# A change to a kernel

A Trainium2 kernel in raw Bass. Each change is traced through the code before it is run; then its result is given, and at the end why.

## The inputs

From the reference program:

~~~python
D_MODEL = 1024
BATCH = 1
SEQ = 128
DEPTH = 2
DEC_BATCH = 1
DEC_SEQ = 512
PAST_LEN = 128
GRID_W = 64
HEAD_DIM = 64
MLA_HEADS = 6
MLA_Q_LORA = 256
MLA_KV_LORA = 128
MLA_NOPE = 64
MLA_ROPE = 32
MLA_V = 64
NA_HEADS = 4
NA_WIN_ROWS = 8
NA_WIN_COLS = 16
GQA_HEADS = 6
GQA_KV_HEADS = 2
MIX_W = MLA_HEADS * MLA_V + NA_HEADS * HEAD_DIM + GQA_HEADS * HEAD_DIM
D_FF = -(-8 * D_MODEL // (3 * 256)) * 256
ROPE_THETA = 10000.0
Q_BLOCK = 128
EPS = 1e-6
NEG_INF = -1e30
OFF_CKV = MLA_Q_LORA
OFF_KROPE = OFF_CKV + MLA_KV_LORA
OFF_NA = OFF_KROPE + MLA_ROPE
OFF_GQA = OFF_NA + 3 * NA_HEADS * HEAD_DIM
OFF_GK = OFF_GQA + GQA_HEADS * HEAD_DIM
OFF_GV = OFF_GK + GQA_KV_HEADS * HEAD_DIM
IN_COLS = OFF_GV + GQA_KV_HEADS * HEAD_DIM
kernel_name = 'hybrid_mla_natten_gqa_diffusion_step'
~~~

The reference program's inputs, by name, type and shape:

~~~text
x_prompt: float32 [1, 128, 1024]
x_sample: float32 [1, 512, 1024]
cache_mla_ckv: float32 [1, 2, 128, 128]
cache_mla_krope: float32 [1, 2, 128, 32]
cache_na_k: float32 [1, 2, 128, 4, 64]
cache_na_v: float32 [1, 2, 128, 4, 64]
cache_gqa_k: float32 [1, 2, 128, 2, 64]
cache_gqa_v: float32 [1, 2, 128, 2, 64]
c: float32 [1, 1024]
c_ctx: float32 [1024]
w_ada: float32 [2, 1024, 6144]
b_ada: float32 [2, 6144]
norm_mix_g: float32 [2, 1024]
norm_ffn_g: float32 [2, 1024]
w_in: float32 [2, 1024, 1824]
mla_q_norm_g: float32 [2, 256]
mla_kv_norm_g: float32 [2, 128]
w_q_up: float32 [2, 256, 576]
w_kv_up: float32 [2, 128, 768]
na_rpb: float32 [2, 4, 15, 31]
gqa_q_norm_g: float32 [2, 64]
gqa_k_norm_g: float32 [2, 64]
w_out: float32 [2, 1024, 1024]
w_gate: float32 [2, 1024, 2816]
w_up: float32 [2, 1024, 2816]
w_down: float32 [2, 2816, 1024]
final_norm_g: float32 [1024]
~~~

## The kernel

This version passes the check below. Parts that the changes do not touch are left out, as marked.

~~~python
from contextlib import ExitStack
import concourse.bass as bass
from concourse import mybir
F32 = mybir.dt.float32
F32R = mybir.dt.float32r
ALU = mybir.AluOpType
ACT = mybir.ActivationFunctionType
AX = mybir.AxisListType
P = 128
DM = 1024
KD = DM // P
LAT, CTX, T = 512, 128, 640
HALF = T // 2
NT = T // P
# ... lines 15 to 17 left out
OFF_CKV, OFF_KR, OFF_G = 256, 384, 416
G_K = OFF_G + 384
G_V = OFF_G + 512
# ... lines 21 to 23 left out
G_CHUNKS = 4
IC = 6
ICW = IN_COLS // IC
QW = 576
# ... lines 28 to 40 left out
KEYS = 768
# ... lines 42 to 44 left out
HEADS = [("na", h) for h in range(4)] + [("mla", h) for h in range(6)] + [("gqa", h) for h in range(6)]
# ... lines 46 to 58 left out
def key_slot(g):
    kind, h = HEADS[g]
    return (h // 3, h % 3 == 0) if kind == "gqa" else (g % 2, True)
def prep_steps(g):
    kind, h = HEADS[g]
    if kind == "mla":
        s = [("Qa", g), ("Ka", g), ("QKb", g)]
        if h < 2:
            s.append(("Kpe", g))
        return s
    return [("Ka", g), ("Qa", g), ("Qb", g)] if key_slot(g)[1] else [("Qa", g), ("Qb", g)]
def schedule():
    def before_bank7(g):
        steps = [("BM", g)] if HEADS[g][0] == "na" else []
        return steps + [("C", g)]
    slots = 5 * NH + 7
    extra = [[] for _ in range(2 * slots)]
    def spread(steps, first, count):
        for n, st in enumerate(steps):
            extra[2 * first + n * 2 * count // len(steps)].append(st)
    for g in range(NH):
        at = [0, 5, 7, 8] if g % 2 else [0, 2, 4, 6, 8, 9]
        turns = []
        if g + 1 < NH:
            extra[10 * g] += before_bank7(g + 1)
            turns += [("M",) + s for s in prep_steps(g + 1)]
        if g % 2 == 0:
            if HEADS[g][0] == "mla":
                turns += [("M", "Va", g), ("M", "Vb", g)]
            else:
# ... lines 89 to 103 stand in the diff
    trans = []
    for g in range(NH):
        trans += [("T", g, m) for m in range(5)]
    for n in range(slots):
        if n < 5 * NH:
            order.append(("S", n // 5, n % 5))
# ... lines 110 to 113 left out
        if prompt:
            order.append(("TP", k // 10 - 1))
        order += extra[2 * n]
        if 0 <= k < len(trans):
            order.append(trans[k])
        if prompt:
            order.append(("OF", k // 10 - 1))
        order += extra[2 * n + 1]
# ... lines 122 to 131 left out
LATE_G = 3
# ... lines 133 to 144 left out
def build(nc, a, out):
    ctx = ExitStack()
    with ctx:
        def sem(name):
            return ctx.enter_context(nc.semaphore(name))
        def sb(name, shape, dt=F32, scope=ctx):
            return scope.enter_context(nc.sbuf_tensor(name, shape, dt))
# ... lines 152 to 154 left out
        still = sb("still", [P, 512], F32R, s0)
        s0.close()
        ada_w = sb("ada_w", [P, 2, DM])
        mod = sb("mod", [P, DEPTH, NADA, 2])
        coef = sb("coef", [P, 2, KD, 2])
        rstd = sb("rstd", [P, T])
# ... lines 161 to 167 stand in the diff
        qn_g = sb("qn_g", [P, DEPTH, 2])
        kv_g = sb("kv_g", [P, P])
        g8 = sb("g8", [P, 512])
        rope = sb("rope", [P, 4, 2, 96])
        mask = sb("mask", [P, NA_COLS // ROWS])
# ... lines 173 to 219 left out
        qm = sb("qm", [P, NT, QW])
# ... lines 221 to 234 left out
        K = sb("K", [P, 2, 2, KEYS], F32R)
# ... lines 236 to 240 left out
        ztmp = sb("ztmp", [P, 512])
# ... lines 242 to 271 left out
        wi_ready = sem("wi_ready")
        z_ps = sem("z_ps")
        z_done = sem("z_done")
# ... lines 275 to 285 left out
        cT_ready = sem("cT_ready")
# ... lines 287 to 289 left out
        qm_done = sem("qm_done")
        q_roped = sem("q_roped")
        g_norm = sem("g_norm")
        g_roped = sem("g_roped")
        kv_out = sem("kv_out")
# ... lines 295 to 300 stand in the diff
        misc_ps = sem("misc_ps")
        misc_hi = sem("misc_hi")
        misc_done = sem("misc_done")
        kc_hi = sem("kc_hi")
        v_hi = sem("v_hi")
# ... lines 306 to 342 left out
        passed_po = sem("passed_po")
        y_out = sem("y_out")
        XD = KD + FB * KD
        def settled(eng, passed):
            eng.sem_inc(passed, 1)
# ... lines 348 to 351 left out
        def v_sources(g, q):
# ... lines 353 to 355 left out
            for slot in range(2):
                c0 = NA_V + 64 * (h + slot) if kind == "na" else G_V + 64 * ((h + slot) // 3)
                cc = 64 * (h + slot) if kind == "na" else 64 * ((h + slot) // 3)
                cache = vc_na if kind == "na" else vc_g
                d0 = 128 * slot
                res.append((V[:, pair % 2, q, 0:NT, d0:d0 + 64], z[:, 0:NT, c0:c0 + 64], V[:, pair % 2, 0, 0:NT, d0:d0 + 64]))
                res.append((V[:, pair % 2, q, 5, d0:d0 + 64], cache[:, cc:cc + 64], V[:, pair % 2, 0, 5, d0:d0 + 64]))
# ... lines 363 to 399 left out
        def norm_unit(po, l, u):
# ... lines 401 to 404 left out
            elif kind == "na":
# ... lines 406 to 408 left out
            po.wait_ge(rinv_ready, l * UNITS + u + 1)
            po.tensor_scalar(t, t, rinv[:, u:u + 1], 1.0, ALU.mult, ALU.mult).then_inc(p_ready, 1)
        @block.sync
        def _(sp):
# ... lines 413 to 419 left out
            def wi_load(l, c):
                if c >= 2:
                    sp.wait_ge(wi_ready, l * IC + c - 1)
                sp.dma_start(wi_raw[:, c % 2], a["w_in"][l, :, c * ICW:(c + 1) * ICW]
                             .rearrange("(k p) n -> p k n", p=P)).then_inc(wi_in[c % 2], 16)
            for l in range(DEPTH):
                if l == 0:
                    sp.dma_start(silu_c[:], a["cond"].unsqueeze(0).broadcast_to([P, 2, DM])).then_inc(cond_in, 16)
# ... lines 428 to 451 left out
                for c in range(1, IC):
                    if c + 1 < IC:
# ... lines 454 to 462 left out
                sp.wait_ge(z_done, l * IC * NT + IC * NT)
                window(sp, l, 0)
                for name, c0, w in (("o_kr", OFF_KR, 32), ("o_nak", NA_K, 256), ("o_nav", NA_V, 256), ("o_gv", G_V, P)):
                    sp.dma_start(out[name][l], z[:, tile, c0:c0 + w]).then_inc(kv_out, 16)
                sp.wait_ge(c_norm, l * NT + NT)
                sp.dma_start(out["o_ckv"][l], z[:, tile, OFF_CKV:OFF_KR]).then_inc(norm_out, 16)
# ... lines 469 to 476 left out
                for o in range(KD):
# ... lines 478 to 481 left out
                    if o == 1:
# ... lines 483 to 486 left out
                        if l + 1 < DEPTH:
                            sp.dma_start(silu_f[:], a["cond"].unsqueeze(0).broadcast_to([P, 2, DM])).then_inc(cond_in, 16)
# ... lines 489 to 514 left out
        def _(pe):
# ... lines 516 to 531 left out
            def end_norm(n):
                pe.wait_ge(acc_pool, n // 2 * (KD - 3))
                pe.wait_ge(x_done, n // 2 * XD)
                token_sums(n, rstd, True, False)
# ... lines 536 to 547 left out
            def misc_step(l, what, g):
# ... lines 549 to 552 left out
                settled(pe, passed_pe)
                if what in ("Qa", "Qb"):
                    if kind == "mla" and g == 4:
                        pe.wait_ge(q_roped, 8 * l + 8)
                    if kind == "gqa" and what == "Qa" and h == 0:
                        pe.wait_ge(g_roped, l * 4 + 4)
                        settled(pe, passed_pe)
                if what == "Qa" or (what == "Ka" and kind != "mla") or what in ("Qb", "QKb"):
                    ts_ = range(4) if what in ("Qa", "Ka") else [4]
                    for t in ts_:
                        o0 = (t % 4) * P
                        if kind == "mla":
                            m = pe.transpose(ps[0:96, 7, o0:o0 + P], qm[:, t, h * 96:(h + 1) * 96], ident[:])
                            if what == "QKb" and h < 2:
                                m = pe.transpose(ps[0:96, 7, P:2 * P], z[:, t, OFF_KR - 64:OFF_G], ident[:])
                        else:
                            qc = (NA_Q if kind == "na" else OFF_G) + 64 * h
                            kc = NA_K + 64 * h if kind == "na" else G_K + 64 * (h // 3)
                            c0 = kc if what == "Ka" else qc
                            if kind == "gqa" and what == "Ka" and h == 0 and t == 0:
                                pe.wait_ge(g_roped, l * 4 + 4)
                                pe.wait_ge(g_norm, l * NT + NT)
                                settled(pe, passed_pe)
# ... lines 576 to 578 left out
                    if what == "QKb":
                        m = split_mm(ps[0:64, 7, 256:512], wkv[:, 0, h * P:h * P + 64], wkv[:, 1, h * P:h * P + 64],
                                     ckvT[:, 0, LAT:KEYS], ckvT[:, 1, LAT:KEYS], True, True)
                elif what == "Ka":
                    if g == 4:
                        pe.wait_ge(wkv_ready, l + 1)
                    m = split_mm(ps[0:64, 7, :], wkv[:, 0, h * P:h * P + 64], wkv[:, 1, h * P:h * P + 64],
                                 ckvT[:, 0, 0:LAT], ckvT[:, 1, 0:LAT], True, True)
                elif what == "Kpe":
                    for t in range(4):
                        m = pe.transpose(ps[0:96, 7, t * P:(t + 1) * P], z[:, t, OFF_KR - 64:OFF_G], ident[:])
                else:
                    tiles = [0, 1, 2, 3] if what == "Va" else [4, 5]
                    for n, t in enumerate(tiles):
                        k0 = {4: 640, 5: LAT}.get(t, t * P)
# ... lines 594 to 599 left out
            def latents(l, e):
                if e < 3:
                    for t in range(4):
                        m = pe.transpose(ps[:, latent_bank(e), t * P:(t + 1) * P], z[:, t, e * P:(e + 1) * P], ident[:])
                else:
                    pe.wait_ge(qm_done, l * 2 * NT + 7)
                    for n in range(3):
                        m = pe.transpose(ps[:, latent_bank(e), n * P:(n + 1) * P], z[:, 4, n * P:(n + 1) * P], ident[:])
# ... lines 608 to 614 stand in the diff
                    pe.wait_ge(qm_done, l * 2 * NT + n - 1)
                for e in range(2):
                    m = split_mm(ps[:, query_bank(n), 0:288], cqT[:, e, 0, t * P:(t + 1) * P], cqT[:, e, 1, t * P:(t + 1) * P],
                                 wq[:, e, 0, j * 288:(j + 1) * 288], wq[:, e, 1, j * 288:(j + 1) * 288], e == 0, e == 1)
                m.then_inc(qm_ps, 1)
            def ada_natural(pair):
# ... lines 621 to 627 left out
            for l in range(DEPTH):
# ... lines 629 to 643 left out
                for c in range(IC):
                    pe.wait_ge(wi_ready, l * IC + c + 1)
# ... lines 646 to 654 left out
                    for t in range(NT):
                        n = c * NT + t
                        if n >= 6:
                            pe.wait_ge(z_done, l * IC * NT + n - 5)
# ... lines 659 to 662 left out
                pe.wait_ge(z_done, l * IC * NT + IC * NT)
# ... lines 664 to 676 left out
                for s in SCHED:
                    if s[0] == "S":
# ... lines 679 to 689 left out
                        elif kind == "na":
                            m0, m1 = NA_M[i]
                            w = (m1 - m0 + 1) * P
                            parts = [(bk, 0, w, m0 * P), (bk, w, P, LAT)]
                        else:
                            parts = [(bk, 0, HALF, 0), (bk + 1, 0, HALF, HALF)]
                        for n, (bank, c0, w, k0) in enumerate(parts):
                            dst = ps[:, bank, c0:c0 + w]
                            first = c0 == 0
                            if kind == "mla":
                                m = split_mm(dst, Q[0:96, gb, 0, qs], Q[0:96, gb, 1, qs], K[0:96, kb, 0, k0:k0 + w],
                                             K[0:96, kb, 1, k0:k0 + w], first, True)
                            else:
                                pe.matmul(dst, Q[:, gb, 0, qs], K[:, kb, 0, k0:k0 + w], start=first, stop=False,
                                          skip_group_check=True)
# ... lines 705 to 711 stand in the diff
                        if kind == "na" and u >= 9:
                            keep_busy(1, 2)
                    elif s[0] == "T":
                        _, g, mt = s
                        kind = HEADS[g][0]
                        n = T_AT[s]
                        if mt == 0:
                            pe.wait_ge(p_ready, l * UNITS + 5 * g + 4)
                        if n >= 2:
                            pe.wait_ge(pT_ready, l * TS + n - 1)
                        a0, a1 = na_range(mt) if kind == "na" else (0, 3)
                        for i in range(a0, a1 + 1):
                            if kind == "na":
# ... lines 725 to 731 left out
                        def pv(g=g, mt=mt, n=n, a0=a0, a1=a1):
                            pair, slot = g // 2, g % 2
                            if slot == 0 and mt == 0:
                                if kind_of_pair(pair) == "mla":
                                    pe.wait_ge(misc_done, l * NM + MISC_AT[("Vb", 2 * pair)] + 1)
                                else:
# ... lines 738 to 743 stand in the diff
                            lh, ll = (V[:, pair % 2, q, vt, 64 * slot:64 * slot + P] for q in range(2))
                            m = split_mm(ps[:, 6, c0:c1], lh, ll, pT_at(n, 0, c0, c1), pT_at(n, 1, c0, c1),
                                         slot == 0 and mt == 0, False)
                            m.then_inc(pv_done, 1)
                        pending.append(pv)
                    elif s[0] == "TP":
# ... lines 750 to 767 left out
                        pending.append(pvp)
                    elif s[0] == "CT":
                        latents(l, s[1])
                    elif s[0] == "QU":
# ... lines 772 to 789 left out
                token_sums(n, rstd, True, False)
# ... lines 791 to 856 left out
        def _(sc):
# ... lines 858 to 865 left out
            def rms(n):
                sc.wait_ge(ss_done, n + 1)
                sums = ps[:, NORM_BANK[n], 0:2 * NT].rearrange("p (t a) -> p t a", a=2)[:, :, 0]
                sc.activation(rms5[:], sums, ACT.Sqrt, scale=1.0 / DM, bias=eps[:]).then_inc(rms_ready, 1)
            def modulated(l, nrm):
# ... lines 871 to 873 left out
                for k in range(KD):
# ... lines 875 to 878 left out
                    for q, (c0, c1) in enumerate(((0, LAT), (LAT, T))):
# ... lines 880 to 888 left out
            def cached_keys(l, g):
# ... lines 890 to 893 left out
                if kind == "na":
                    sc.activation(K[:, kb, 0, LAT:640], kc_na[:, h, :], ACT.Copy).then_inc(kc_hi, 1)
                elif kind == "gqa" and new_keys:
                    sc.activation(K[:, kb, 0, LAT:640], kc_g[:, h // 3, :], ACT.Copy).then_inc(kc_hi, 1)
                elif kind == "mla" and h < 2:
                    sc.activation(K[64:96, kb, 0, LAT:640], kc_pe[64:96, :], ACT.Copy).then_inc(kc_hi, 1)
            def misc_hi_part(l, what, g):
# ... lines 901 to 906 left out
                if what == "Qa":
                    i = sc.activation(Q[0:hi, gb, 0, 0:LAT], ps[0:hi, bank, :], ACT.Copy, scale=scale)
                elif what in ("Qb", "QKb"):
                    i = sc.activation(Q[0:hi, gb, 0, LAT:T], ps[0:hi, bank, 0:P], ACT.Copy, scale=scale)
                    if kind == "mla":
                        if h < 2:
                            sc.activation(K[64:96, kb, 0, 640:KEYS], ps[64:96, 7, P:2 * P], ACT.Copy)
                        i = sc.activation(K[0:64, kb, 0, LAT:KEYS], ps[0:64, 7, 256:512], ACT.Copy)
                    if kind != "mla" and new_keys:
                        for r0 in (0, 64):
                            i = sc.activation(K[r0:r0 + 64, kb, 0, 640:KEYS], ps[0:64, bank, P:2 * P], ACT.Copy)
                elif what == "Ka":
                    for r0 in (0,) if kind == "mla" else (0, 64):
                        i = sc.activation(K[r0:r0 + 64, kb, 0, 0:LAT], ps[0:64, 7, :], ACT.Copy)
                elif what == "Kpe":
                    i = sc.activation(K[64:96, kb, 0, 0:LAT], ps[64:96, 7, :], ACT.Copy)
# ... lines 923 to 930 left out
            def latents_hi(l, e):
                bank = latent_bank(e)
                sc.wait_ge(cT_ps, l * 4 + e + 1)
                settled(sc, passed_sc)
                if e < 2:
                    i = sc.activation(cqT[:, e, 0, 0:LAT], ps[:, bank, :], ACT.Copy, scale=qn_g[:, l, e:e + 1])
                elif e == 2:
                    i = sc.activation(ckvT[:, 0, 0:LAT], ps[:, bank, :], ACT.Copy)
                else:
                    for q in range(2):
                        sc.activation(cqT[:, q, 0, LAT:T], ps[:, bank, q * P:(q + 1) * P], ACT.Copy, scale=qn_g[:, l, q:q + 1])
                    i = sc.activation(ckvT[:, 0, 640:KEYS], ps[:, bank, 2 * P:3 * P], ACT.Copy)
                i.then_inc(cT_hi, 1)
            def queries_out(l, n):
                t, j = n // 2, n % 2
                sc.wait_ge(qm_ps, l * 2 * NT + n + 1)
                sc.activation(qm[:, t, j * 288:(j + 1) * 288], ps[:, query_bank(n), 0:288], ACT.Copy).then_inc(qm_done, 1)
            def exponentials(l, u):
# ... lines 949 to 958 left out
                elif kind == "na":
# ... lines 960 to 964 left out
                sc.activation(dst, src, ACT.Exp, bias=negmax[:, u:u + 1], accum_out=rsum[:, u:u + 1]).then_inc(exp_done, 1)
            for k in range(KD):
                sc.dma_start(x[:, k, :], a["x"][k * P:(k + 1) * P, :]).then_inc(x_in, 16)
            for l in range(DEPTH):
                if l == 0:
                    sc.wait_ge(cond_in, 16)
                    sc.activation(silu_c[:], silu_c[:], ACT.Silu).then_inc(silu_done, 1)
                    sc.wait_ge(cond_k_in, 16)
                    sc.activation(silu_k[:], silu_k[:], ACT.Silu).then_inc(silu_k_done, 1)
                    for dst, src in ((b_ada, a["b_ada"]), (norm_g, a["norm_g"]), (ident, a["ident"]), (fin_g, a["fin_g"]),
                                     (qn_g, a["qn_g"]), (rope, a["rope"]), (mask, a["mask"])):
# ... lines 976 to 984 left out
                def g_square(t, squares):
                    if t:
                        sc.wait_ge(gstat, l * NT + t)
                    sc.activation(squares, z[:, t, OFF_G:G_V], ACT.Square).then_inc(gsq, 1)
                def g_rms():
                    sc.wait_ge(cstat_ms, 2 * l + 2)
                    sc.activation(stat[:, :, 2:10], stat[:, :, 2:10], ACT.Sqrt).then_inc(cstat_rms, 1)
                def wi_split(c):
                    sc.wait_ge(wi_in[c % 2], 16 * (l * (IC // 2) + c // 2 + 1))
                    if c >= 2:
                        sc.wait_ge(z_ps, l * IC * NT + (c - 1) * NT)
                    sc.activation(wi[:, c % 2, 0], wi_raw[:, c % 2], ACT.Copy).then_inc(wi_hi, 1)
                wi_split(0)
                modulated(l, 0)
                wi_split(1)
                for c in range(IC):
                    for t in range(NT):
# ... lines 1002 to 1012 stand in the diff
                        sc.wait_ge(wq_in, 16 * l + 16)
                        sc.activation(wq[:, :, 0, :], wq_raw[:], ACT.Copy).then_inc(wqk_hi, 1)
                    if c == 3:
                        sc.wait_ge(z_done, l * IC * NT + 2 * NT)
                        for t in range(NT):
                            sc.activation(rstd[:, 0:256], z[:, t, 0:256], ACT.Square, accum_out=stat[:, t, 0:1]).then_inc(act_own, 1)
                            sc.wait_ge(act_own, l * 2 * NT + 2 * t + 1)
# ... lines 1020 to 1029 stand in the diff
                for what, g in MISC[:3]:
                    misc_hi_part(l, what, g)
                for e in range(3):
                    latents_hi(l, e)
                for s in SCHED:
                    if s[0] == "S":
                        for u in in_flight(S_AT[s], 1):
                            exponentials(l, u)
                    elif s[0] in ("T", "TP"):
# ... lines 1039 to 1041 left out
                        else:
                            a0, a1 = na_range(s[2]) if HEADS[s[1]][0] == "na" else (0, 3)
# ... lines 1044 to 1047 left out
                        sc.activation(pT_at(n, 0, c0, c1), ps[:, 4 + n % 2, c0:c1], ACT.Copy).then_inc(pT_hi, 1)
                    elif s[0] == "OL":
                        sc.wait_ge(pv_done, l * TS + T_AT[("TP", s[1])])
                        sc.activation(hT[:, PAIR_TILE[s[1]], 0, 0:LAT], ps[:, 6, :], ACT.Copy).then_inc(o_hi, 1)
                    elif s[0] == "OP":
                        sc.wait_ge(pv_done, l * TS + T_AT[("TP", s[1])] + 1)
# ... lines 1054 to 1060 stand in the diff
                    elif s[0] == "M":
                        misc_hi_part(l, *s[1:])
                    elif s[0] == "WK":
                        sc.wait_ge(wkv_in, 16 * l + 16)
# ... lines 1065 to 1074 stand in the diff
                        if pair >= 2:
                            sc.wait_ge(pv_done, l * TS + T_AT[("TP", pair - 2)] + 1)
                        else:
                            sc.wait_ge(vz_done, 2 * l + pair + 1)
# ... lines 1079 to 1085 stand in the diff
                        sc.wait_ge(y_ps, l * XD + o - 1)
                    sc.activation(wo[:, o % 2, 0], wo_raw[:, o % 2], ACT.Copy).then_inc(wo_hi, 1)
                    if o >= 3:
                        square(2 * l + 1, l * XD + 2, o - 3)
# ... lines 1090 to 1096 stand in the diff
                        sc.activation(gw[:, w, 0, :, cols], gw_raw[:, w, :, cols], ACT.Copy).then_inc(gw_hi, 1)
                sc.wait_ge(gw_in, 32 * l * FB + 32)
                gw_split(0, 0)
                gw_split(0, 1)
                for k in range(5, KD):
# ... lines 1102 to 1108 stand in the diff
                        for hf_ in range(2):
                            sc.wait_ge(gu_ps, base * 2 + 4 * j + hf_ + 1)
                            sc.activation(sl[:, hf_], ps[:, 4 * j + hf_, 0:HALF], ACT.Silu).then_inc(sl_ready, 1)
                        if j == 0:
                            sc.wait_ge(dw_in, 16 * (l * FB + b) + 16)
                            sc.wait_ge(y_ps, l * XD + KD + b * KD)
# ... lines 1115 to 1117 left out
                            sc.activation(act[:, j, 0, hf_ * HALF:(hf_ + 1) * HALF], mm[:, hf_], ACT.Copy).then_inc(act_hi, 1)
                        if not last:
                            if j == 0:
                                sc.wait_ge(gw_in, 32 * (l * FB + b) + 64)
                            sc.wait_ge(gu_ps, base * 2 + 4 * j + 4)
                            gw_split(b + 1, j)
# ... lines 1124 to 1130 stand in the diff
                rms(2 * l + 2)
        @block.vector
        def _(ve):
            def f(t):
                return t.bitcast(F32)
            def lo(dst, src, hi):
# ... lines 1137 to 1152 left out
            def ada_bias(l, t0, t1):
                ve.wait_ge(dots, 2 * dot_at(l, t1))
                ve.tensor_tensor(mod[:, l, t0:t1, :], mod[:, l, t0:t1, :],
                                 b_ada[:, l, t0:t1].unsqueeze(2).broadcast_to([P, t1 - t0, 2]), ALU.add).then_inc(ada_done, 1)
            def coefs(l, nrm):
                t0 = 24 * nrm + 8
                ve.wait_ge(ada_done, 2 * l + nrm + 1)
                ve.scalar_tensor_tensor(out=coef[:, nrm], in0=mod[:, l, t0:t0 + KD, :], scalar=1.0,
                                        in1=norm_g[:, l, nrm, :].unsqueeze(2).broadcast_to([P, KD, 2]),
                                        op0=ALU.add, op1=ALU.mult).then_inc(coef_done, 1)
            def add_square(l, k):
                ve.wait_ge(sq_ready, (2 * l + 1) * KD + k + 1)
                if k == 1:
                    ve.tensor_tensor(rstd[:], sq[:, 0], sq[:, 1], ALU.add).then_inc(acc_dve, 1)
                elif k >= 2:
                    ve.wait_ge(acc_dve, l * (KD - 2) + k - 1)
                    ve.tensor_tensor(rstd[:], rstd[:], sq[:, k % 2], ALU.add).then_inc(acc_dve, 1)
# ... lines 1170 to 1172 left out
            def spread():
                return ps[:, 6:8, :].rearrange("p a b -> p (a b)")[:, 0:T]
            def modulated(l, nrm):
# ... lines 1176 to 1179 left out
                for k in range(KD + 1):
                    if k < KD:
                        if k >= 2:
                            ve.wait_ge(h_hi, base + k - 1)
                        ve.tensor_tensor(tn[:, k % 2], x[:, k], spread(), ALU.mult).then_inc(tn_ready, 1)
                        if k in HF_DVE:
# ... lines 1186 to 1189 left out
                            for q, (c0, c1) in enumerate(((0, LAT), (LAT, T))):
# ... lines 1191 to 1198 left out
            def residual(l, y, o, banks, part):
                ve.wait_ge(y_ps, y)
                for hf_, c0, c1, q in ((0, 0, HALF, 0), (1, HALF, LAT, 0), (1, LAT, T, 1)):
# ... lines 1202 to 1206 left out
            def cached_keys(l, g):
                kind, h = HEADS[g]
                gb, (kb, new_keys) = g % 2, key_slot(g)
                if kind == "na":
                    n, src, r = g, kc_na[0:64, h, :], slice(0, 64)
                elif kind == "gqa" and new_keys:
                    n, src, r = 6 + kb, kc_g[0:64, h // 3, :], slice(0, 64)
                elif kind == "mla" and h < 2:
                    n, src, r = g, kc_pe[64:96, :], slice(64, 96)
# ... lines 1216 to 1222 stand in the diff
                kind, h = HEADS[g]
                gb, (kb, new_keys) = g % 2, key_slot(g)
                bank = misc_bank(what, g)
                ve.wait_ge(misc_hi, l * NM + MISC_AT[(what, g)] + 1)
                if what in ("Qa", "Qb", "QKb"):
                    c0, c1 = (0, LAT) if what == "Qa" else (LAT, T)
# ... lines 1229 to 1234 left out
                    if what == "QKb":
                        if h < 2:
                            lo(K[64:96, kb, 1, 640:KEYS], ps[64:96, 7, P:2 * P], K[64:96, kb, 0, 640:KEYS])
                        i = lo(K[0:64, kb, 1, LAT:KEYS], ps[0:64, 7, 256:512], K[0:64, kb, 0, LAT:KEYS])
                    if what == "Qb" and kind != "mla" and new_keys:
                        i = lo(K[0:64, kb, 1, 640:KEYS], ps[0:64, bank, P:2 * P], K[0:64, kb, 0, 640:KEYS])
                elif what == "Ka":
                    r = slice(0, 64)
                    i = lo(K[r, kb, 1, 0:LAT], ps[r, 7, :], K[r, kb, 0, 0:LAT])
                elif what == "Kpe":
                    i = lo(K[64:96, kb, 1, 0:LAT], ps[64:96, 7, :], K[64:96, kb, 0, 0:LAT])
# ... lines 1246 to 1251 left out
            def latents_lo(l, e):
                bank = latent_bank(e)
                ve.wait_ge(cT_hi, l * 4 + e + 1)
                if e < 2:
                    i = ve.scalar_tensor_tensor(out=cqT[:, e, 1, 0:LAT], in0=ps[:, bank, :], scalar=qn_g[:, l, e:e + 1],
                                                in1=f(cqT[:, e, 0, 0:LAT]), op0=ALU.mult, op1=ALU.subtract)
                elif e == 2:
                    i = lo(ckvT[:, 1, 0:LAT], ps[:, bank, :], ckvT[:, 0, 0:LAT])
                else:
                    for q in range(2):
                        ve.scalar_tensor_tensor(out=cqT[:, q, 1, LAT:T], in0=ps[:, bank, q * P:(q + 1) * P],
                                                scalar=qn_g[:, l, q:q + 1], in1=f(cqT[:, q, 0, LAT:T]),
                                                op0=ALU.mult, op1=ALU.subtract)
                    i = lo(ckvT[:, 1, 640:KEYS], ps[:, bank, 2 * P:3 * P], ckvT[:, 0, 640:KEYS])
                i.then_inc(cT_ready, 1)
            ve.sem_inc(x_done, 1)
            ve.sem_inc(act_ready, 1)
            for l in range(DEPTH):
# ... lines 1270 to 1277 left out
                def g_sum(t, squares):
                    ve.wait_ge(gsq, l * NT + t + 1)
                    ve.tensor_reduce(stat[:, t, 2:10], squares.rearrange("p (h d) -> p h d", h=8), AX.X, ALU.add).then_inc(gstat, 1)
                def g_mean():
                    ve.wait_ge(gstat, l * NT + NT)
                    ve.tensor_scalar(stat[:, :, 2:10], stat[:, :, 2:10], 1.0 / 64, EPS, ALU.mult, ALU.add).then_inc(cstat_ms, 1)
                def g_scale(t):
                    zg = z[:, t, OFF_G:G_V].rearrange("p (h d) -> p h d", h=8)
# ... lines 1286 to 1289 left out
                    ve.tensor_tensor(zg, zg, stat[:, t, 2:10].unsqueeze(2).broadcast_to([P, 8, 64]), ALU.mult).then_inc(dve_own, 1)
                    ve.wait_ge(dve_own, l * NT + t + 1)
                    ve.tensor_tensor(z[:, t, OFF_G:G_V], z[:, t, OFF_G:G_V], g8[:], ALU.mult).then_inc(g_norm, 1)
                def wi_split(c):
                    ve.wait_ge(wi_hi, l * IC + c + 1)
                    lo(wi[:, c % 2, 1], wi_raw[:, c % 2], wi[:, c % 2, 0]).then_inc(wi_ready, 1)
                wi_split(0)
                if l == 0:
                    ve.wait_ge(const_in, 16 * 7)
                    ve.wait_ge(ada_n_ps, BY_PE // 2)
                    ve.tensor_tensor(mod[:, 0, 0:BY_PE, :], ps[:, 3, 0:2 * BY_PE].rearrange("p (t q) -> p t q", q=2),
                                     b_ada[:, 0, 0:BY_PE].unsqueeze(2).broadcast_to([P, BY_PE, 2]), ALU.add)
                    ada_bias(l, BY_PE, ADA1)
                    coefs(l, 0)
                modulated(l, 0)
                for c in range(1, IC):
                    wi_split(c)
                    if c == IC - 1:
# ... lines 1308 to 1317 stand in the diff
                    if c == 4:
                        ve.wait_ge(wqk_hi, 3 * l + 1)
                        lo(wq[:, :, 1, :], wq_raw[:], wq[:, :, 0, :]).then_inc(wq_ready, 1)
                ve.wait_ge(cstat_rms, 2 * l + 1)
                ve.reciprocal(stat[:, :, 0:2], stat[:, :, 0:2]).then_inc(cstat, 1)
                ve.wait_ge(cstat, 2 * l + 1)
                ve.wait_ge(small_in, (l + 1) * 160)
                for t in range(NT):
                    ve.tensor_scalar(z[:, t, 0:256], z[:, t, 0:256], stat[:, t, 0:1], None, ALU.mult)
                    ve.scalar_tensor_tensor(out=z[:, t, OFF_CKV:OFF_KR], in0=z[:, t, OFF_CKV:OFF_KR],
# ... lines 1328 to 1337 left out
                for s in SCHED:
                    if s[0] == "S":
# ... lines 1340 to 1346 left out
                        elif kind == "na":
# ... lines 1348 to 1358 left out
                    elif s[0] in ("T", "TP"):
# ... lines 1360 to 1362 left out
                        else:
                            a0, a1 = na_range(s[2]) if HEADS[s[1]][0] == "na" else (0, 3)
# ... lines 1365 to 1367 left out
                    elif s[0] in ("OL", "OP"):
                        o = PAIR_TILE[s[1]]
                        part, bank, c0, c1 = (0, 6, 0, LAT) if s[0] == "OL" else (1, 7, LAT, T)
                        ve.wait_ge(o_hi, l * 2 * NP + 2 * s[1] + part + 1)
                        lo(hT[:, o, 1, c0:c1], ps[:, bank, 0:c1 - c0], hT[:, o, 0, c0:c1]).then_inc(o_ready, 1)
                    elif s[0] == "CL" or s[0] == "CT":
                        latents_lo(l, s[1])
                    elif s[0] == "C":
                        cached_keys(l, s[1])
                    elif s[0] == "M":
                        misc_lo_part(l, *s[1:])
                    elif s[0] == "WK":
# ... lines 1380 to 1389 stand in the diff
                        for dst, src, hi in v_sources(g, 1):
                            i = lo(dst, src, hi)
                        i.then_inc(v_ready, 1)
                    elif s[0] == "GZ" and l == 0:
                        g_scale(s[1])
# ... lines 1395 to 1419 left out
                if l == 0:
                    ve.wait_ge(dots, 2 * dot_at(0, NADA - 1) + 2)
                    ve.tensor_tensor(mod[:, 0, GATE[0]:NADA, :], mod[:, 0, GATE[0]:NADA, :],
                                     b_ada[:, 0, GATE[0]:NADA].unsqueeze(2).broadcast_to([P, KD, 2]), ALU.add)
# ... lines 1424 to 1467 left out
            for k in range(KD):
                ve.scalar_tensor_tensor(out=x[:, k], in0=x[:, k], scalar=fin_g[:, k:k + 1], in1=spread(),
                                        op0=ALU.mult, op1=ALU.mult).then_inc(y_ready, 1)
        @block.gpsimd
        def _(po):
            def rotate(own, n, d, view, cos, sin, tmp):
                w = d // 4
                halves = view.rearrange("p h (a b w) -> p h a b w", a=2, b=2)
                s4 = sin.rearrange("p (a b w) -> p a b w", a=2, b=2)
                t4 = tmp.rearrange("p h (a b w) -> p h a b w", a=2, b=2)
                for b in range(2):
                    po.tensor_tensor(t4[:, :, :, b, :], halves[:, :, :, 1 - b, :],
                                     s4[:, :, b, :].unsqueeze(1).broadcast_to([P, n, 2, w]), ALU.mult).then_inc(pool_own, 1)
                po.wait_ge(pool_own, own + 2)
                po.tensor_tensor(view, view, cos.unsqueeze(1).broadcast_to([P, n, d]), ALU.mult).then_inc(pool_own, 1)
                po.wait_ge(pool_own, own + 3)
                return po.tensor_tensor(view, view, tmp, ALU.add)
            OWN = 3 * 12
            po.memset(ones[:], 1.0).then_inc(ones_set, 1)
            po.memset(eps[:], EPS).then_inc(ones_set, 1)
            def add_squares(l):
                for k in range(1, KD - 2):
                    po.wait_ge(sq_ready, (2 * l + 2) * KD + k + 1)
                    if k == 1:
                        po.tensor_tensor(rstd[:], sq[:, 0], sq[:, 1], ALU.add).then_inc(acc_pool, 1)
                    else:
                        po.wait_ge(acc_pool, l * (KD - 3) + k - 1)
                        po.tensor_tensor(rstd[:], rstd[:], sq[:, k % 2], ALU.add).then_inc(acc_pool, 1)
            for l in range(DEPTH):
                def g_rotate(t, turn):
                    po.wait_ge(g_norm, l * NT + t + 1)
                    view = z[:, t, OFF_G:G_V].rearrange("p (h d) -> p h d", h=8)
# ... lines 1500 to 1511 stand in the diff
                    for t in range(LATE_G):
                        g_rotate(t, rstd[:, 0:512])
# ... lines 1514 to 1520 stand in the diff
                        if h:
                            po.wait_ge(win_in, 16 * (3 * l + h))
                        else:
                            po.wait_ge(win_first, 16 * l + 16)
                        if h >= 2:
                            po.wait_ge(max_ready, l * UNITS + 5 * (h - 1))
                        for n in range(4):
# ... lines 1528 to 1531 left out
                            src = bass.AP(tensor=w.tensor, offset=w.offset + WIN - 1 - 15 * kc0,
                                          ap=[list(w.ap[0]), [-15, cols], [-1, ROWS]])
                            c0 = NA_OFF[n]
                            po.tensor_tensor(bias_h[:, h % 2, c0:c0 + cols * ROWS].rearrange("p (c r) -> p c r", r=ROWS), src,
                                             mask[:, c0 // ROWS:c0 // ROWS + cols].unsqueeze(2).broadcast_to([P, cols, ROWS]),
                                             ALU.add).then_inc(bias_ready, 1)
# ... lines 1538 to 1557 stand in the diff
                    elif s[0] == "QU" and s[1] == 9:
                        po.wait_ge(qm_ps, l * 2 * NT + 2 * NT)
                        value_zeros(1)
                    elif s[0] == "GZ" and (0 if l == 0 else LATE_G) <= s[1] < 4:
                        g_rotate(s[1], ztmp[:])
                add_squares(l)
def constants():
    import numpy as np
    t = np.arange(LAT)
# ... lines 1567 to 1575 left out
    rope = np.stack([np.concatenate([cg, cm], 1), np.concatenate([sg, sm], 1)], 1).reshape(4, P, 2, 96)
    rope = np.ascontiguousarray(rope.transpose(1, 0, 2, 3)).astype(np.float32)
    parts = []
    for n in range(4):
# ... lines 1580 to 1583 left out
        parts.append(np.where((k >= start) & (k < start + 16), 0.0, -1e30))
    mask = np.concatenate(parts, 1).astype(np.float32)
    return rope, mask, np.eye(P, dtype=np.float32)
def kernel(**inputs):
# ... lines 1588 to 1591 left out
    rope, mask, ident = constants()
    xs = g["x_sample"][0].reshape(ROWS, GRID_W, DM).transpose(1, 0, 2).reshape(LAT, DM)
# ... lines 1594 to 1597 left out
    arrays = {
# ... lines 1599 to 1608 left out
        "rope": rope, "mask": mask, "ident": ident,
# ... lines 1610 to 1628 left out
    ys = y[:LAT].reshape(GRID_W, ROWS, DM).transpose(1, 0, 2).reshape(1, LAT, DM)
    return (np.ascontiguousarray(y[LAT:])[None], np.ascontiguousarray(ys),
# ... lines 1631 to 1633 left out
~~~

## The check

Each version is built for the chip and then run in the instruction-level simulator with its race detector on. The run must end, and the outputs must be finite and agree with the reference within bounds. A version can fail by a data race, a semaphore race, a deadlock, NaN or inf, wrong values, a read of memory that it has not written, or a refusal by the build. The simulator fills memory that was never written with NaN and refuses most reads of bytes that still belong to an earlier tile.

## Change 1, to the kernel above

~~~diff
--- before.py
+++ after.py
@@ -89,15 +89,16 @@
                 extra[10 * g + 7].append(("V", g))
         for n, st in enumerate(turns):
             extra[10 * g + at[n]].append(st)
-    spread([("CL", 0), ("CL", 1), ("CL", 2)], 0, 2)
-    for n in range(8):
-        extra[2 * (2 + n // 2) + 1].append(("QU", n))
-    extra[13].append(("CT", 3))
-    extra[15].append(("QU", 8))
-    extra[17].append(("QU", 9))
-    spread([("KR", t) for t in range(4)], 1, 4)
+    extra[3] += [("CL", 0), ("CL", 1)]
+    extra[5] += [("CL", 2)]
+    for n in range(0, 8, 2):
+        extra[6 + n] = [("QU", n), ("QU", n + 1)] + extra[6 + n]
+        extra[7 + n] += [("QE", n), ("QE", n + 1)]
+    extra[14] = [("CT", 3)] + extra[14]
+    for n in range(8, 10):
+        extra[2 * n] = [("QU", n)] + extra[2 * n]
+        extra[2 * n + 1].append(("QE", n))
     spread([("QR", t) for t in range(4)], 5, 8)
-    spread([("GS", t) for t in range(NT)] + [("GR",)], 8, 16)
     spread([("WK",)], 6, 1)
     spread([("GZ", t) for t in range(NT)], 25, 18)
     order = [("BM", 0)]
@@ -161,7 +162,7 @@
         rms5 = sb("rms5", [P, NT])
         rstd5 = sb("rstd5", [P, NT])
         eps = sb("eps", [P, 1])
-        warm = sb("warm", [P, 1])
+        warm = sb("warm", [P, 4])
         b_ada = sb("b_ada", [P, DEPTH, NADA])
         norm_g = sb("norm_g", [P, DEPTH, 2, KD])
         fin_g = sb("fin_g", [P, KD])
@@ -295,6 +296,7 @@
         norm_out = sem("norm_out")
         vz_done = sem("vz_done")
         still_set = sem("still_set")
+        key_zeros = sem("key_zeros")
         win_first = sem("win_first")
         win_in = sem("win_in")
         bias_ready = sem("bias_ready")
@@ -608,7 +610,7 @@
                 m.then_inc(cT_ps, 1)
             def queries(l, n):
                 t, j = n // 2, n % 2
-                pe.wait_ge(cT_ready, l * 4 + (3 if t < 4 else 4))
+                pe.wait_ge(cT_ready, l * 4 + (2 if t < 4 else 4))
                 if n == 0:
                     pe.wait_ge(wq_ready, l + 1)
                 if n >= 2:
@@ -705,7 +707,7 @@
                                 m = pe.matmul(dst, Q[:, gb, 0, qs], K[:, kb, 1, k0:k0 + w], start=False, stop=True,
                                               skip_group_check=True)
                         m.then_inc(s_ready, 1)
-                        if u < 2:
+                        if u < 3:
                             keep_busy(4, 3)
                         if u == 9:
                             pe.wait_ge(qm_done, l * 2 * NT + 2 * NT)
@@ -738,6 +740,8 @@
                                     pe.wait_ge(v_ready, l * NV + v_at(pair) + 1)
                                 if pair > 0:
                                     pe.wait_ge(o_ready, l * 2 * NP + 2 * pair - 1)
+                            if n == 0:
+                                pe.wait_ge(cT_ready, l * 4 + 3)
                             pe.wait_ge(pT_ready, l * TS + n + 1)
                             vt = 5 if mt == 4 else mt
                             c0, c1 = a0 * P, (a1 + 1) * P
@@ -1002,11 +1006,11 @@
                         n = c * NT + t
                         sc.wait_ge(z_ps, l * IC * NT + n + 1)
                         sc.activation(z[:, t, c * ICW:(c + 1) * ICW], ps[:, n % 6, 0:ICW], ACT.Copy).then_inc(z_done, 1)
-                        if c == 4 and t == (NT - 1 if (l == 0) else 1):
+                        if c == 4 and t == (NT - 1 if l == 0 else 1):
                             sc.wait_ge(cstat_ms, 2 * l + 1)
                             sc.activation(stat[:, :, 0:2], stat[:, :, 0:2], ACT.Sqrt).then_inc(cstat_rms, 1)
-                            if not (l == 0):
-                                g_rms()
+                            g_rms()
+                            sc.activation(warm[:, 3:4], eps[:], ACT.Exp)
                     if c + 2 < IC:
                         wi_split(c + 2)
                     if c == 2:
@@ -1020,10 +1024,9 @@
                             i = sc.activation(rstd[:, 0:P], z[:, t, OFF_CKV:OFF_KR], ACT.Square, accum_out=stat[:, t, 1:2])
                             i.then_inc(act_own, 1)
                             sc.wait_ge(act_own, l * 2 * NT + 2 * t + 2)
-                        if l:
-                            sc.wait_ge(z_done, l * IC * NT + G_CHUNKS * NT)
-                            for t in range(NT):
-                                g_square(t, rstd[:, 0:512])
+                        sc.wait_ge(z_done, l * IC * NT + G_CHUNKS * NT)
+                        for t in range(NT):
+                            g_square(t, rstd[:, 0:512])
                 sc.wait_ge(z_done, l * IC * NT + IC * NT)
                 sc.wait_ge(small_in, (l + 1) * 160)
                 cached_keys(l, 0)
@@ -1054,7 +1057,7 @@
                         sc.activation(hT[:, PAIR_TILE[s[1]], 0, LAT:T], ps[:, 7, 0:P], ACT.Copy).then_inc(o_hi, 1)
                     elif s[0] == "CT":
                         latents_hi(l, s[1])
-                    elif s[0] == "QU":
+                    elif s[0] == "QE":
                         queries_out(l, s[1])
                     elif s[0] == "C":
                         cached_keys(l, s[1])
@@ -1065,10 +1068,6 @@
                         settled(sc, passed_sc)
                         sc.activation(wkv[:, 0], wkv_raw[:], ACT.Copy).then_inc(wqk_hi, 1)
                         sc.activation(ckvT[:, 0, LAT:640], kc_mla[:], ACT.Copy).then_inc(wqk_hi, 1)
-                    elif s[0] == "GS" and l == 0:
-                        g_square(s[1], ztmp[:])
-                    elif s[0] == "GR" and l == 0:
-                        g_rms()
                     elif s[0] == "V":
                         g = s[1]
                         pair = g // 2
@@ -1079,7 +1078,7 @@
                         for dst, src, _ in v_sources(g, 0):
                             i = sc.activation(dst, src, ACT.Copy)
                         i.then_inc(v_hi, 1)
-                sc.activation(warm[:], eps[:], ACT.Sqrt)
+                sc.activation(warm[:, 0:1], eps[:], ACT.Sqrt)
                 for o in range(KD):
                     sc.wait_ge(wo_in[o % 2], 16 * (l * (KD // 2) + o // 2 + 1))
                     if o >= 2:
@@ -1090,7 +1089,7 @@
                     if o == 2 and l + 1 < DEPTH:
                         sc.wait_ge(cond_in, 32)
                         sc.activation(silu_f[:], silu_f[:], ACT.Silu).then_inc(silu_done, 1)
-                        sc.activation(warm[:], eps[:], ACT.Sqrt)
+                        sc.activation(warm[:, 0:1], eps[:], ACT.Sqrt)
                 def gw_split(b, j):
                     cols = slice(j * P, (j + 1) * P)
                     for w in range(2):
@@ -1102,7 +1101,7 @@
                     square(2 * l + 1, l * XD + 2, k)
                 rms(2 * l + 1)
                 modulated(l, 1)
-                sc.activation(warm[:], eps[:], ACT.Silu)
+                sc.activation(warm[:, 0:1], eps[:], ACT.Silu)
                 def ffn_block(b, last):
                     base = (l * FB + b) * 4
                     for j in range(2):
@@ -1124,7 +1123,7 @@
                 with sc.Fori(0, FB - 1) as b:
                     ffn_block(b, False)
                 ffn_block(FB - 1, True)
-                sc.activation(warm[:], eps[:], ACT.Sqrt)
+                sc.activation(warm[:, 0:1], eps[:], ACT.Sqrt)
                 sc.wait_ge(act_ready, (l + 1) * FB * 4 + 1)
                 for k in range(KD):
                     square(2 * l + 2, (l + 1) * XD + 1 - KD + 1, k)
@@ -1216,7 +1215,9 @@
                 else:
                     return
                 ve.wait_ge(kc_hi, l * 8 + n + 1)
-                if kind == "gqa" or kind == "na" and h < 2:
+                if kind == "na" and h == 0:
+                    ve.wait_ge(key_zeros, l + 1)
+                if kind == "gqa":
                     ve.memset(K[64:P, kb, 1, :].bitcast(F32), 0.0)
                 lo(K[r, kb, 1, LAT:640], src, K[r, kb, 0, LAT:640])
             def misc_lo_part(l, what, g):
@@ -1308,10 +1309,9 @@
                         ve.wait_ge(act_own, (l + 1) * 2 * NT)
                         ve.tensor_scalar(stat[:, :, 0:1], stat[:, :, 0:1], 1.0 / 256, EPS, ALU.mult, ALU.add)
                         ve.tensor_scalar(stat[:, :, 1:2], stat[:, :, 1:2], 1.0 / P, EPS, ALU.mult, ALU.add).then_inc(cstat_ms, 1)
-                        if l:
-                            for t in range(NT):
-                                g_sum(t, rstd[:, 0:512])
-                            g_mean()
+                        for t in range(NT):
+                            g_sum(t, rstd[:, 0:512])
+                        g_mean()
                     if l == 0:
                         for t in REST[REST_AT[c]:REST_AT[c + 1]]:
                             ada(l, t)
@@ -1380,10 +1380,6 @@
                         ve.wait_ge(wqk_hi, 3 * l + 3)
                         lo(wkv[:, 1], wkv_raw[:], wkv[:, 0])
                         lo(ckvT[:, 1, LAT:640], kc_mla[:], ckvT[:, 0, LAT:640]).then_inc(wkv_ready, 1)
-                    elif s[0] == "GS" and l == 0:
-                        g_sum(s[1], ztmp[:])
-                    elif s[0] == "GR" and l == 0:
-                        g_mean()
                     elif s[0] == "V":
                         g = s[1]
                         ve.wait_ge(v_hi, l * NV + v_at(g // 2) + 1)
@@ -1500,12 +1496,21 @@
                     tmp = turn.rearrange("p (h d) -> p h d", h=8)
                     if t:
                         po.wait_ge(g_roped, l * 4 + t)
-                    rotate(l * OWN + (24 if l == 0 or t >= LATE_G else 0) + 3 * t, 8, 64, view, rope[:, t, 0, 0:64], rope[:, t, 1, 0:64], tmp).then_inc(g_roped, 1)
+                    rotate(l * OWN + (24 if l == 0 or t >= LATE_G else 12) + 3 * t, 8, 64, view, rope[:, t, 0, 0:64], rope[:, t, 1, 0:64], tmp).then_inc(g_roped, 1)
                     po.wait_ge(g_roped, l * 4 + t + 1)
                 def value_zeros(half):
                     zeros = V[:, half, 0, 0, 64:P].bitcast(F32)
                     po.memset(bass.AP(tensor=zeros.tensor, offset=zeros.offset, ap=[list(zeros.ap[0]), [192, 12], [1, 64]]),
                               0.0).then_inc(vz_done, 1)
+                po.wait_ge(z_done, l * IC * NT + 2 * NT)
+                for t in range(4):
+                    if t:
+                        po.wait_ge(q_roped, l * 8 + t)
+                    rotate(l * OWN + 3 * t, 1, 32, z[:, t, OFF_KR:OFF_G].unsqueeze(1), rope[:, t, 0, 64:96], rope[:, t, 1, 64:96],
+                           rstd[:, LAT:LAT + 32].unsqueeze(1)).then_inc(q_roped, 1)
+                po.wait_ge(wi_ready, l * IC + IC)
+                settled(po, passed_po)
+                po.memset(K[:, :, 1, :].bitcast(F32), 0.0).then_inc(key_zeros, 1)
                 po.wait_ge(dots, 2 * dot_at(l, NADA - 1 if l else REST[-1]) + 2)
                 po.memset(still[:].bitcast(F32), 0.0).then_inc(still_set, 1)
                 if l:
@@ -1514,7 +1519,6 @@
                 po.wait_ge(z_done, l * IC * NT + IC * NT)
                 settled(po, passed_po)
                 value_zeros(0)
-                turned = 0
                 for s in SCHED:
                     if s[0] == "BM":
                         h = s[1]
@@ -1538,20 +1542,14 @@
                         if h + 1 < 4:
                             po.wait_ge(bias_ready, l * 16 + 4 * h + 4)
                             window(po, l, h + 1)
-                    elif s[0] in ("KR", "QR"):
+                    elif s[0] == "QR":
                         t = s[1]
-                        if s[0] == "QR":
-                            po.wait_ge(qm_done, l * 2 * NT + 2 * t + 2)
-                        if turned:
-                            po.wait_ge(q_roped, l * 8 + turned)
-                        if s[0] == "KR":
-                            n, view = 1, z[:, t, OFF_KR:OFF_G].unsqueeze(1)
-                        else:
-                            n, view = 6, qm[:, t, :].rearrange("p (h d) -> p h d", h=6)[:, :, 64:96]
-                        tmp = rstd[:, 0:32 * n].rearrange("p (h d) -> p h d", h=n)
-                        rotate(l * OWN + (3 * LATE_G if l else 0) + 3 * turned, n, 32, view, rope[:, t, 0, 64:96], rope[:, t, 1, 64:96],
+                        po.wait_ge(qm_done, l * 2 * NT + 2 * t + 2)
+                        po.wait_ge(q_roped, l * 8 + 4 + t)
+                        view = qm[:, t, :].rearrange("p (h d) -> p h d", h=6)[:, :, 64:96]
+                        tmp = rstd[:, 0:192].rearrange("p (h d) -> p h d", h=6)
+                        rotate(l * OWN + 12 + (3 * LATE_G if l else 0) + 3 * t, 6, 32, view, rope[:, t, 0, 64:96], rope[:, t, 1, 64:96],
                                tmp).then_inc(q_roped, 1)
-                        turned += 1
                     elif s[0] == "S":
                         for u in in_flight(S_AT[s], 2):
                             norm_unit(po, l, u)
~~~

### Trace

1. The hunks in order.
- schedule(): CL, QU and CT move, a new step QE appears, and KR, GS and GR leave.
- `warm` grows to 4 columns.
- New semaphore `key_zeros`.
- `queries` waits cT_ready for 2 instead of 3 when t < 4.
- `keep_busy` runs for `u < 3`; a cT_ready wait is added before PV 0.
- ScalarE: `g_rms`, `g_square` and an Exp into `warm[:, 3:4]` run in both layers; QE replaces QU; GS and GR go; the other `warm` writes narrow to column 0.
- VectorE: `key_zeros` wait, no `na` memset, `g_sum`/`g_mean` in both layers, GS/GR gone.
- GpSimd: rotations of z columns 384:416 and a memset of K's low half go before the schedule; the pool_own bases and q_roped waits change.

2. ScalarE statistics for l = 0. Block `c == 3` now waits `z_done >= 20`, which this engine's own four chunks give. `g_square(1)` then waits `gstat >= 1`. Could VectorE be stuck? It reaches `g_sum` at c = 5 after wi_hi = 6. `wi_split(c + 2)` stands ahead of the c == 3 block, so wi_hi reaches 6 first. It needs z_ps 20, and to finish chunk 3 PE needs z_done n-5 and wi_ready 4, which VectorE posts at c = 3, before any `g_sum`. The act_own total of 10 is posted before the squares. At c = 4, t = 4, cstat_ms 1 and then 2 come from the mean step and `g_mean`, which needs gstat 5, all squares having been issued at c == 3. No cycle.

3. GpSimd key rotations. ICW = 1824/6 = 304, so columns 384:416 lie in chunk 1 and `z_done >= 10` covers them. The scratch is `rstd[:, LAT:LAT + 32]`, columns 512:544; the ScalarE squares use 0:256, 0:128 and 0:512. These are disjoint. Rope arrives through const_in; VectorE waits 16 * 7 before `modulated(l, 0)`, on which z depends. ScalarE squares 256:384 and 416:928, again beside the rotated columns.

4. pool_own bases. Each rotation posts 3. Layer 0: keys at 0, 3, 6, 9; QR at 12, 15, 18, 21; GZ at 24 to 33; total 36 = OWN. Layer 1 from 36: keys 0 to 9, `g_rotate` t = 0..2 at 12, 15, 18, QR at 21 to 30, GZ 3 at 24 + 9 = 33. The counts match. q_roped: QR t waits 8l + 4 + t; the keys have given 4 and QR ends at 8, what PE's g == 4 wait needs.

5. K low half. Does any `na` slot lose its zeros? The Pool memset covers both kb, all partitions and 768 columns. VectorE waits `key_zeros >= l + 1` at head 0 before its first low write, and its later low writes follow in its own queue. mla rows 0:96 come after, and gqa keeps its memset of 64:P. Whether K shares bytes with a weight buffer stands in omitted lines; `wi_ready >= l * IC + IC` is the guard shown. Neither operand is in PSUM, which GpSimd may not touch according to the Trainium skill's PSUM page.

6. Placement of the query steps. The appending loop is: S of slot n, then `extra[2 * n]`, then the T step, then `extra[2 * n + 1]`. New positions:
- CL 0, 1 in extra[3] (slot 1), CL 2 in extra[5] (slot 2);
- QU 0, 1 in extra[6] (slot 3), QE 0, 1 in extra[7];
- QU 2, 3 in slot 4, QU 4, 5 in slot 5, QU 6, 7 in slot 6, QE 7 in extra[13];
- CT 3 in extra[14] (slot 7);
- QU 8 in extra[16] (slot 8), QE 8 in extra[17];
- QU 9 in extra[18] (slot 9), QE 9 in extra[19].
QU 0 waits cT_ready 2, given by CL 0 and CL 1. QU 2 waits qm_done 1 and QU 3 waits 2, both given by QE 0 and 1. CT 3 waits qm_done 7, given by QE 6 in extra[13]. QU 8 waits cT_ready 4 and qm_done 7. These are in order.

7. The early cT_ready value. Latent 2's bank may still be read when QU 0 issues. The bank functions are omitted; the added `if n == 0: pe.wait_ge(cT_ready, l * 4 + 3)` before PV's write to bank 6 looks like the matching guard, while the query banks cannot be checked.

8. One more wait on qm_done is on PE inside the S branch: `if u == 9: pe.wait_ge(qm_done, l * 2 * NT + 2 * NT)`. With NT = 5 and l = 0 this asks for 10. The loop gives `("S", n // 5, n % 5)`, and units count 5 per head (`5 * g + 4` in T's p_ready wait), so unit 9 is S(1, 4), slot 9.

9. Who can make qm_done 10 by then? Only `queries_out` posts it, one per QE. Its tenth call waits `qm_ps >= l * 2 * NT + 10`, posted by `queries(l, 9)` on PE. Before the change QU 9 was in extra[17], the end of slot 8, ahead of S(1, 4). Now it is in extra[18], and `order.append(("S", ...))` for n = 9 comes before `order += extra[2 * n]`. PE therefore meets the wait for 10 with only QU 0 to 8 issued, so qm_done can reach 9 at most.

10. Could another path release PE? ScalarE may run on to QE 9, where it waits for qm_ps 10, which needs PE. VectorE and GpSimd post neither qm_ps nor qm_done; GpSimd itself waits qm_ps 10 at QU 9. Lines 110 to 113, the PE unit-number lines and the QU body are omitted. For QU 9 to precede the wait they would have to reorder the list or renumber the unit, and nothing printed points that way.

11. Remaining places. `warm[:, 3:4]` is within the 4 columns. `keep_busy` at u = 2 is in slot 2, ahead of QU 0 on the same PE queue. Removed GS/GR steps take their waits with them, and those counts moved to c == 3 and c == 5 whole.

12. Weighing. The query-bank question is only possible and undecidable here. The wait at unit 9 is certain on every interleaving, in layer 0: PE holds for qm_done 10, ScalarE for qm_ps 10, and PE has not issued the matmul that would post it. The forecast is a deadlock.

Verdict before the run: it deadlocks (chance of passing: 5 in 100).

### Result

The version deadlocked.

~~~text
DeadlockException: Deadlock detected!
simulate(): machine quiescent with 11 timeline(s) still parked — deadlock:
  Core 0: PE waits for ACT, ACT waits for PE.
  The program has branches, so an instruction said to be still to come may never run.
  Core 0: PE is stuck at I-1552 (Matmult, kernel.py:545): qm_done (Sem155) is 9 and must be >= 10. ACT I-8012 (Activation, kernel.py:951) would add 1, but comes 2 instructions after I-8009, where ACT is stuck; 10 more instructions would add to it.
  Core 0: ACT is stuck at I-8009 (EventSemaphore, just before kernel.py:1051): pT_ps (Sem179) is 3 and must be >= 4. PE I-1564 (Matmult, kernel.py:731) would add 1, but comes 10 instructions after I-1552, where PE is stuck; 172 more instructions would add to it.
  Core 0: PL is stuck at I-13868 (Memset, kernel.py:1503): qm_ps (Sem154) is 9 and must be >= 10. PE I-1561 (Matmult, kernel.py:521) would add 1, but comes 8 instructions after I-1552, where PE is stuck; 10 more instructions would add to it.
  Core 0: DVE is stuck at I-10277 (TensorTensor, kernel.py:1136): pT_hi (Sem180) is 3 and must be >= 4. ACT I-8010 (Activation, kernel.py:1051) would add 1, but comes 1 instruction after I-8009, where ACT is stuck; 172 more 
~~~

## Trying a fix

Steps 8 to 10 found it: PE holds at qm_done 9 of 10 with QU 9 queued behind, while ACT waits for pT_ps 4 ahead of QE 9. The repair moves the unit-9 wait and the filler behind it to unit 10, keeping the new query placement.

~~~diff
--- before.py
+++ after.py
@@ -710,7 +710,7 @@
                         if u < 3:
                             keep_busy(4, 3)
-                        if u == 9:
+                        if u == 10:
                             pe.wait_ge(qm_done, l * 2 * NT + 2 * NT)
-                        if kind == "na" and u >= 9:
+                        if kind == "na" and u >= 10:
                             keep_busy(1, 2)
                     elif s[0] == "T":
~~~

QU 9 and QE 9 both stand in slot 9, so PE reaches unit 10 with the tenth query issued and ScalarE needs nothing from slot 10 to copy it out. The filler still follows the wait, so no query bank is overwritten early, and no printed count includes it. The risk is a second fault that the deadlock hid, most likely in left-out bank choices or in the early memset of K. Chance of passing: 77 in 100.

The patched version passed the check.

The run confirms that moving the wait and the filler to unit 10 ends the deadlock; the patched version was not run on a chip. The patch cures the fault and gives up one filler call in each layer, at unit 9. Putting QU 9 and QE 9 back in `extra[17]` is another place, untried. The forecast's "no query bank is overwritten early" is a guess, as the bank functions are left out.

## Why change 1 failed

The deciding rule comes from the code: a queue cannot pass a wait whose increment depends on its own later instruction. Before the change the last query step and its copy both stood at the end of slot 8, in `extra[17]`, so the count was complete before unit 9 had to be passed. A chip would hang too, since the Trainium skill's page on debugging hangs names unsatisfiable semaphore waits as a cause; this was not run.

The trace in hindsight. Steps 8 and 9 decided it and hold. Step 10 is false in "ScalarE may run on to QE 9, where it waits for qm_ps 10", and step 12 repeats it with "ScalarE for qm_ps 10". ScalarE stops earlier, at `pT_ps` 3 needing 4, because the T step stands before `extra[2 * n + 1]`. The engine waiting for `qm_ps` 10 is GpSimd. Step 11 is inexact where it puts all the moved counts at c == 3 and c == 5: `g_rms`, with its `cstat_ms` wait, stands at c == 4, as step 2 has it.

The result settles step 10's doubt about omitted lines: nothing reorders QU 9 ahead of the wait. Step 7 rested on omitted bank functions, and step 5 on an unseen buffer overlap. The failing run settles neither; the patched version keeps those lines and the checker found no fault in them.

To carry over. When producer steps in a shared schedule move to later slots, find every wait at a fixed place for a count they feed, such as `if u == 9`. Check that each producer step needed for that count and placed on the waiting queue still stands before the wait. Check also that the engine posting the count does not first need an increment that only an instruction behind that wait can give.
